# A change to a kernel

A Trainium2 kernel in raw Bass. Each change is traced through the code before it is run; then its result is given, and at the end why.

## The inputs

From the reference program:

~~~python
D_MODEL = 1024
BATCH = 1
SEQ = 1024
DEPTH = 1
DEC_BATCH = 8
DEC_SEQ = 1
PAST_LEN = 256
PAGE_SIZE = 128
N_HEADS = 8
HEAD_DIM = 64
V_DIM = 2 * HEAD_DIM
QK_WIDTH = N_HEADS * 2 * HEAD_DIM
ATTN_WIDTH = N_HEADS * V_DIM
ROPE_THETA = 10000.0
Q_BLOCK = 128
POOL_WINDOWS = (2, 4, 8, 16)
POOL_GROUPS = len(POOL_WINDOWS)
POOL_GROUP_DIM = 128
POOL_WIDTH = POOL_GROUPS * POOL_GROUP_DIM
POOL_OUT_DIM = D_MODEL // POOL_GROUPS
POOL_BUF = max(POOL_WINDOWS) - 1
N_BRANCHES = 2
IN_COLS = 2 * QK_WIDTH + ATTN_WIDTH + POOL_WIDTH + N_BRANCHES * D_MODEL
N_GROUPS = 4
EXPERTS_PER_GROUP = 4
N_EXPERTS = N_GROUPS * EXPERTS_PER_GROUP
TOP_K_IN_GROUP = 2
EXPERT_FF = D_MODEL // 4
LN_EPS = 1e-5
SUBLN_EPS = 1e-5
N_MOD = 6
kernel_name = "hybrid_pool_diffattn_hmoe_decode_step"
~~~

The reference program's inputs, by name, type and shape:

~~~text
x_prompt: float32 [1, 1024, 1024]
x_sample: float32 [8, 1, 1024]
cache_k: float32 [1, 20, 128, 8, 2, 64]
cache_v: float32 [1, 20, 128, 8, 128]
state_pool: float32 [1, 8, 15, 512]
page_table: int32 [8, 2]
c_prompt: float32 [1, 1024]
c_sample: float32 [8, 1024]
w_ada: float32 [1, 1024, 6144]
b_ada: float32 [1, 6144]
w_in: float32 [1, 1024, 5632]
lambda_q1: float32 [1, 64]
lambda_k1: float32 [1, 64]
lambda_q2: float32 [1, 64]
lambda_k2: float32 [1, 64]
subln_g: float32 [1, 128]
w_pool: float32 [1, 4, 128, 256]
pool_scale: float32 [1, 1024]
w_out: float32 [1, 1024, 1024]
ln1_g: float32 [1, 1024]
ln1_b: float32 [1, 1024]
w_group: float32 [1, 1024, 4]
b_group: float32 [1, 4]
w_router: float32 [1, 1024, 16]
b_router: float32 [1, 16]
w_e_gate: float32 [1, 16, 1024, 256]
w_e_up: float32 [1, 16, 1024, 256]
w_e_down: float32 [1, 16, 256, 1024]
ln2_g: float32 [1, 1024]
ln2_b: float32 [1, 1024]
~~~

## The kernel

This version passes the check below. Parts that the changes do not touch are left out, as marked.

~~~python
from contextlib import ExitStack
import numpy as np
import concourse.bass as bass
from concourse import mybir
F32 = mybir.dt.float32
F32R = mybir.dt.float32r
BF16 = mybir.dt.bfloat16
I32 = mybir.dt.int32
U32 = mybir.dt.uint32
ALU = mybir.AluOpType
ACT = mybir.ActivationFunctionType
AX = mybir.AxisListType
P = 128
D = 1024
KC = D // P
SEQ = 1024
NS = 8
T = SEQ + NS
PIECE = T // 3
NT = SEQ // P
# ... lines 21 to 43 left out
for _n, _w in (("ident", 128), ("mask", 128), ("tri", 128), ("half", 2), ("lane", 8), ("delta", 64), ("coef_a", 1), ("coef_b", 1),
# ... lines 45 to 49 left out
def constants():
# ... lines 51 to 55 left out
    put("ident", np.eye(P))
# ... lines 57 to 81 left out
    def __init__(self, sem, per, first=0):
        self.sem, self.per, self.first = sem, per, first
# ... lines 84 to 87 left out
class Again:
    def __init__(self, sem, last):
        self.sem, self.last = sem, last
    def wait(self, eng, value):
        eng.wait_ge(self.sem, self.last + value)
class Chain:
    def __init__(self, eng, sem):
        self.eng, self.sem, self.base, self.n = eng, sem, 0, 0
# ... lines 96 to 99 left out
    def loop(self, start, end, per):
        chain = self
        class _Loop:
# ... lines 103 to 108 left out
            def __exit__(self, *a):
                r = self.cm.__exit__(*a)
                used = chain.n - self.before
                assert used == per or a[0], ("chained instructions in a turn", used)
# ... lines 113 to 118 left out
def _build(nc, ctx, I, O):
    def sb(name, shape, dt):
        return ctx.enter_context(nc.sbuf_tensor(name, shape, dt))
    def sem(name):
        return ctx.enter_context(nc.semaphore(name))
# ... lines 124 to 148 left out
    ident, ones = const("ident"), const("ones")
    S = ctx.enter_context(nc.psum_tensor("S", [P, 2048], F32))
    T0 = ctx.enter_context(nc.psum_tensor("T0", [P, 512], F32))
    AB = ctx.enter_context(nc.psum_tensor("AB", [P, 1024], F32))
    OB = ctx.enter_context(nc.psum_tensor("OB", [P, 512], F32))
    TB = [T0, AB[:, 0:512]]
    PB = AB[:, 512:1024]
    Sb = [S[:, 512 * i:512 * i + 512] for i in range(4)]
# ... lines 157 to 159 left out
    lamt = smp.take(4)
# ... lines 161 to 185 left out
    x_p = I["x_prompt"].rearrange("b s d -> (b s) d")
    x_s = I["x_sample"].rearrange("b s d -> (b s) d")
    w_in = I["w_in"][0].rearrange("(k p) n -> p k n", p=P)
    w_ada = I["w_ada"][0].rearrange("(k p) n -> p k n", p=P)
# ... lines 190 to 195 left out
    ck = I["cache_k"][0].rearrange("n p h m d -> n p h (m d)")
    cv = I["cache_v"][0]
# ... lines 198 to 206 left out
    cossin = f.take(2 * T, 2, T)
    xr = f.take(9 * D, 9, D)
# ... lines 209 to 214 left out
    adaw = [f.take(KC * AW, KC, AW) for _ in range(2)]
    ada_one = f.at - KC * AW
    adaw.append(f.take(KC * AW, KC, AW))
# ... lines 218 to 220 left out
    lamv = f.take(256, 4, 64)
    hs32 = f.take(64, 8, 8)
    NADA = NMOD * D // AW
    EARLY = 8
    CHUNK = [0, 4, 1, 5, 2, 6, 3, 7] + list(range(EARLY, NADA))
    ABUF = [n % 3 for n in range(EARLY)] + [(n - EARLY) % 3 for n in range(EARLY, NADA)]
# ... lines 227 to 230 left out
    def late_turn(n):
        return (n - EARLY) // 3
    r = Pool_(R, NR)
    hT = [r.take(KC * T, KC, T) for _ in range(2)]
    whl = [[r.take(KC * P, KC, P) for _ in range(2)] for _ in range(2)]
    r_heads = r.at
    ld_c = sem("ld_c")
    ld_ada = [sem(f"ld_ada{i}") for i in range(3)]
    ld_x = sem("ld_x")
    ld_small = sem("ld_small")
# ... lines 241 to 243 left out
    cT_done, silu_done, cT_copied = sem("cT_done"), sem("silu_done"), sem("cT_copied")
    modT_done, modT_copied = sem("modT_done"), sem("modT_copied")
# ... lines 246 to 249 left out
    lam_sum = sem("lam_sum")
# ... lines 251 to 282 left out
    state_st = sem("state_st")
# ... lines 284 to 288 left out
    cosT, sinT = cossin[:, 0, :], cossin[:, 1, :]
# ... lines 290 to 300 left out
    assert f.at - 3 * T >= ada_one + KC * AW // 2 - KC * P
    swp = [f.take(PIECE) for _ in range(2)]
    wraw2 = [f.take(KC * P, KC, P) for _ in range(2)]
    wraw = wraw2
    assert f_pool <= f.at - 2 * KC * P and f.at - KC * P <= NF - 1344
# ... lines 306 to 338 left out
    mt32 = [at(a).rearrange("p (k n) -> p k n", k=KC) for a in (0, 1024, 2064)]
# ... lines 340 to 344 left out
    h2T = at(10968).rearrange("p (k n) -> p k n", k=KC)
# ... lines 346 to 349 left out
    wrgv = f.take(KC * 20, KC, 20)
    brg = f.take(20)
    rlv = f.take(180, 9, 20)
    wrg_wide = [F[:, 21240 + 20 * k:21240 + 20 * k + 32] for k in range(KC)]
    lane_sum, lane_sel = [at(7344 + P * i, P) for i in range(2)], at(7600, 20)
    lane_bank = [OB[:, 256 + P * i:256 + P * i + P] for i in range(2)]
    lanes_ready, lanes_copied = Again(pnT_ready.sem, H), Again(w8_done.sem, H)
    assert f.at <= NF - 18 * SLOT_TILES - P
    r3 = Pool_(R, NR)
    wo = [r3.take(KC * D, KC, D) for _ in range(2)]
    r3.at = 2 * KC * T
    mhl = [[r3.take(D, KC, P) for _ in range(2)] for _ in range(3)]
    WB = [AB[:, :], S[:, 0:1024], S[:, 1024:2048]]
    off3 = resum[:, 0:1]
    TABLES = 13
    def at3(n):
        t = NT if n == 0 else n - 1
        return t, NS if n == 0 else P
    wo_landed = [Again(ld_ada[i], 32 * ABUF.count(i)) for i in range(3)] + [Again(swap_landed[i], 64 * 3 * H) for i in range(2)]
    x3_landed, X3 = pool_st, 16 * 4
    off3_done, norm3_done = Again(comb.sem, 8 * H), Again(wt_hi.sem, 10 * H)
# ... lines 371 to 377 stand in the diff
    h2_done = sem("h2_done")
    x1_st, h2_st = [sem(f"x1_st{i}") for i in range(2)], [sem(f"h2_st{i}") for i in range(2)]
    h2T_ready, h2T_copied, rl_ready = sem("h2T_ready"), sem("h2T_copied"), sem("rl_ready")
    x1_ready = sem("x1_ready")
    w12 = sb("w12", [P, 18], F32)
    w1c, w2c = w12[:, 0:9], w12[:, 9:18]
    slot = [sb(f"slot{i}", [P, 9], U32) for i in range(2)]
    idxs = sb("idxs", [P, SLOT_TILES], U32)
    wslot = sb("wslot", [P, SLOT_TILES], F32)
    ws_ready, ws_copied = sem("ws_ready"), sem("ws_copied")
    te = sb("te", [1, 32], I32)
    route_exp, route_exp_done = sem("route_exp"), sem("route_exp_done")
    m_mask, pos_ready, slots_done = sem("m_mask"), sem("pos_ready"), sem("slots_done")
# ... lines 391 to 410 left out
    r3.at = KC * 512 * 4 + 2 * D * 2
    row_hot = r3.take(18 * P, 18, P)
    r3.at = KC * 512 * 2
# ... lines 414 to 419 left out
    raw_g, raw_u = [[at(a, KC * FF).rearrange("p (k n) -> p k n", k=KC) for a in pair] for pair in ((12000, 0), (14048, 2048))]
# ... lines 421 to 427 left out
    gu = [[r4.take(KC * 512, KC, 512) for _ in range(2)] for _ in range(2)]
    dn = [[r4.take(2 * D, 2, D) for _ in range(2)] for _ in range(2)]
    hg = [[r4.take(D, KC, P) for _ in range(2)] for _ in range(2)]
# ... lines 431 to 437 left out
    silu_ok, av_done, avT_ready, avT_hi, avT_lo = sem("silu_ok"), sem("av_done"), sem("avT_ready"), sem("avT_hi"), sem("avT_lo")
    y_copied = sem("y_copied")
    y_st = [sem(f"y_st{i}") for i in range(2)]
    x5 = [at(a + D * i) for a in (12000, 0) for i in range(4)] + [at(14048)]
    ya = [at(4096 + D * i) for i in range(7)] + [at(20192), at(12000)]
    yb, g2s = [at(16096), at(20192)] + [R[:, D * i:D * i + D].bitcast(F32) for i in range(2)], at(13024)
    f = Pool_(F, NF)
    f.at = 11264
    total5 = [f.take(1) for _ in range(3)]
    nmean5 = [f.take(1) for _ in range(3)]
    square5 = [f.take(1) for _ in range(3)]
    rstd5 = [f.take(1) for _ in range(3)]
    aident = f.take(P)
# ... lines 451 to 457 stand in the diff
    mul5, sum5 = Again(h_full, 16), Again(ld_pool, 16)
    square_done, std5, mean_done, total_done = Again(h_hi, 17), Again(h_lo, 16), Again(xT_done, 16), Again(modT_copied, EARLY)
    out_ready, unit5 = Again(ada_done, NADA), Again(uT_copied, 8)
    COLS = (QC, KCOL, VC, GPC, GAC)
    U_CHUNKS = 4
    N_CHUNKS = 5 * H
    def chunk_of(s):
        if s < 3:
            return 0, s
        h, j = divmod(s - 3, 5)
        if h == H - 1:
            return h, 3 + j
        return (h + 1, j) if j < 3 else (h, j)
# ... lines 471 to 478 left out
    PBANK = (PB, TB[1])
    UBANK = (TB[1], TB[1], TB[1], Sb[0])
    POOLBANK = [(TB[0], OB, PB)[n % 3] for n in range(18)] + [(TB[0], OB)[n % 2] for n in range(18, 24)]
    def late_after(n):
        return [EARLY + 2 + n + (n > 5) + (n > 8) + e for e in range(2 if n in (5, 8) else 1)]
    SQBANK = (Sb[1], Sb[3], TB[0])
    SQLAST = (Sb[2], OB, TB[0])
# ... lines 486 to 501 left out
    @block.sync
    def _(sp):
        with nc.allow_non_contiguous_dma(reason="small tables by feature"):
            sp.dma_start(cst[:, :], I["cst"][:, 0:NHELD]).then_inc(ld_c, 16)
            sp.dma_start(crow[0:1, :], I["c_prompt"]).then_inc(ld_c, 16)
            sp.dma_start(crow[1:9, :], I["c_sample"]).then_inc(ld_c, 16)
            def mod_store(n):
                sp.dma_start(mod_d[:, CHUNK[n] * AW:(CHUNK[n] + 1) * AW], modrow[ABUF[n]][0:9, 0:AW]).then_inc(ada_st[ABUF[n]], 16)
            def ada(n):
                b, col = ABUF[n], CHUNK[n] * AW
                if ada_turn(n) > 1:
                    sp.wait_ge(ada_row, max(m for m in range(n) if ABUF[m] == b) + 1)
                if n >= EARLY + 3:
                    mod_store(n - 3)
# ... lines 516 to 542 stand in the diff
                chunk_split(sp, s - 2)
                sp.dma_start(wraw2[s % 2], w_in[:, :, COLS[c] + h * P:COLS[c] + (h + 1) * P]).then_inc(w_landed[s % 2], 16)
            sp.dma_start(stt[0:120, :], I["state_pool"][0].rearrange("b r c -> (b r) c")).then_inc(ld_pool, 16)
            wchunk(UC + P, 1)
            sp.dma_start(wp32, I["w_pool"][0].rearrange("g p n -> p g n")).then_inc(wp_landed, 16)
            for g in range(2, 4):
                w_hi.wait_first(sp, g - 2)
                w_lo.wait_first(sp, g - 2)
                wchunk(UC + g * P, g % 2)
                ada(EARLY + g + 1)
# ... lines 553 to 558 stand in the diff
                if n == EARLY + 14:
                    chunk(1)
            for n in range(NADA - 3, NADA):
                sp.wait_ge(ada_row, n + 1)
                mod_store(n)
            def pages(h, table, landed):
                for n in range(16):
                    sp.dma_start(KV[:, n, :], table[bass.ds(page_of[n], 1), :, h:h + 1, :]
                                 .rearrange("a p h d -> (a p) (h d)")).then_inc(landed, 16)
            def swap(g):
                h, n = kind(g)
                turn = 6 * h + n
                cols = slice((n % 3) * PIECE, (n % 3 + 1) * PIECE)
                dst, src_rows = swp[turn % 2], (q32, k32)[n // 3][:, cols]
                copied(sp, g)
                if turn >= 2:
                    sp.wait_ge(piece_rope.sem, turn - 1)
                for block, source in enumerate((1, 0, 3, 2)):
                    sp.dma_start(dst[32 * block:32 * block + 32, :], src_rows[32 * source:32 * source + 32, :]).then_inc(swap_landed[turn % 2], 16)
# ... lines 578 to 592 left out
            wov = I["w_out"][0].rearrange("(k p) n -> p k n", p=P)
# ... lines 594 to 599 left out
            def columns3(n):
# ... lines 601 to 606 left out
                sp.dma_start(mt32[b][:, 0:heads, 0:rows], mg_d.rearrange("k p n -> p k n")[:, 0:heads, t * P:t * P + rows]).then_inc(m_landed[b].sem, 16)
# ... lines 608 to 614 left out
            def first_w_out():
# ... lines 616 to 619 left out
                table(wrgv[:, :, 0:4], I["w_group"][0].rearrange("(k p) n -> p k n", p=P))
                table(wrgv[:, :, 4:20], I["w_router"][0].rearrange("(k p) n -> p k n", p=P))
                table(row_ids, I["cst"][:, CONST_COLS["row"][0]:CONST_COLS["row"][1]])
                table(brg[:, 0:4], I["b_group"].to_broadcast([P, 4]))
                table(brg[:, 4:20], I["b_router"].to_broadcast([P, 16]))
# ... lines 625 to 633 left out
            def last_tables():
# ... lines 635 to 637 left out
                table(l1b, I["ln1_b"].to_broadcast([P, D]))
# ... lines 639 to 644 left out
                for k, dst, src in ((5, l1g, I["ln1_g"]), (6, sc2b, mod_d[0:1, 4 * D:5 * D]), (7, sh2b, mod_d[0:1, 3 * D:4 * D])):
# ... lines 646 to 695 left out
            sp.dma_start(raw_g[0], I["w_e_gate"][0, 0].rearrange("(k p) n -> p k n", p=P)).then_inc(e_landed[0], 16)
            sp.dma_start(raw_u[0], I["w_e_up"][0, 0].rearrange("(k p) n -> p k n", p=P)).then_inc(e_landed[0], 16)
            for n in range(5, 9):
                rows3(n)
            for b in range(3):
                sp.wait_ge(ada_st[b], 16 * ABUF[EARLY:].count(b))
# ... lines 702 to 709 left out
            def load_gate_up(e, b):
                sp.dma_start(raw_g[b], I["w_e_gate"][0, bass.ds(e, 1)].rearrange("a (k p) n -> p (a k) n", p=P)).then_inc(e_landed[b], 16)
                sp.dma_start(raw_u[b], I["w_e_up"][0, bass.ds(e, 1)].rearrange("a (k p) n -> p (a k) n", p=P)).then_inc(e_landed[b], 16)
            def load_down(e, b):
                sp.dma_start(raw_d[b], I["w_e_down"][0, bass.ds(e, 1)].rearrange("a (k p) n -> p (a k) n", p=P)).then_inc(d_landed[b], 16)
# ... lines 715 to 740 left out
            sp.dma_start(l2g, I["ln2_g"].to_broadcast([P, D])).then_inc(tab5, 16)
            sp.dma_start(l2b, I["ln2_b"].to_broadcast([P, D])).then_inc(tab5, 16)
# ... lines 743 to 750 left out
            for b in range(2):
# ... lines 752 to 755 left out
                for t in range(4 * b, 4 * b + 4):
                    sp.dma_start(x5[t], x1_d[t * P:(t + 1) * P, :]).then_inc(x5_landed[b].sem, 16)
# ... lines 758 to 760 left out
            for t in range(NT + 1):
                out_ready.wait(sp, t + 1)
                sp.dma_start(y_p[t * P:(t + 1) * P, :] if t < NT else y_s, ya[t][0:P if t < NT else NS, :]).then_inc(out_st.sem, 16)
                if t == 2:
                    sp.dma_start(x5[NT][0:NS, :], x1_d[SEQ:T, :]).then_inc(x5_landed[2].sem, 16)
# ... lines 766 to 768 left out
    def _(pe):
        mm, tr = nc.tensor.matmul, nc.tensor.transpose
# ... lines 771 to 774 left out
        pe.wait_ge(ld_c, 48)
        pe.wait_ge(silu_done, 1)
        for k in range(KC):
            last = tr(TB[0][:, 9 * k:9 * k + 9], crow[0:9, k * P:(k + 1) * P], ident[0:9, 0:9])
        last.then_inc(cT_done, 1)
        pe.wait_ge(cT_copied, 1)
        def ada(n, bank):
            pe.wait_ge(ld_ada[ABUF[n]], 32 * ada_turn(n))
            for k in range(KC):
                for j in range(LANES):
                    last = mm(bank[32 * j:32 * j + 9, 0:LW], sTc[:, k, :], adaw[ABUF[n]][:, k, LW * j:LW * j + LW],
                              start=(k == 0), stop=(k == KC - 1), skip_group_check=True)
            last.then_inc(ada_done, 1)
        def modulation(n):
            pe.wait_ge(ada_row, n + 1)
            if n:
                pe.wait_ge(modT_copied, n)
# ... lines 792 to 820 stand in the diff
                pe.wait_ge(late_copied, n - EARLY - 1)
            bank = Sb[2 + n % 2]
            for k in range(KC):
                for j in range(LANES):
                    last = mm(bank[32 * j:32 * j + 9, 0:LW], sTc[:, k, :], adaw[ABUF[n]][:, k, LW * j:LW * j + LW],
                              start=(k == 0), stop=(k == KC - 1), skip_group_check=True)
            last.then_inc(ada_done, 1)
        late(EARLY)
        late(EARLY + 1)
        stage_end(pe, 0)
        def piece(b, s, bank, low):
            x = [t[:, :, s * PIECE:(s + 1) * PIECE] for t in hT]
            for k in range(KC):
                mm(bank[:, 0:PIECE], whl[b][0][:, k, :], x[1][:, k, :], start=(k == 0), stop=False)
                mm(bank[:, 0:PIECE], whl[b][0][:, k, :], x[0][:, k, :], start=False, stop=False)
            low()
            for k in range(KC):
                last = mm(bank[:, 0:PIECE], whl[b][1][:, k, :], x[0][:, k, :], start=False, stop=(k == KC - 1))
            return last
        def state_columns():
            pe.wait_ge(ld_pool, 16)
            for g in range(4):
                last = tr(TB[0][:, 120 * g:120 * g + 120], stt[0:120, g * P:(g + 1) * P], ident[0:120, 0:120])
            last.then_inc(stT_ready, 1)
        def turn_u(g):
# ... lines 846 to 848 left out
            tr(UBANK[g][0:BUF, 0:P], ubuf[g % 2][:, 16 + SEQ - BUF:16 + SEQ], ident)
            tr(UBANK[g][0:NS, P:2 * P], ubuf[g % 2][:, 16 + SEQ:16 + T], ident).then_inc(uT_ready, 1)
# ... lines 851 to 860 left out
        for g in range(4):
            w_hi.wait_first(pe, g)
            for s in range(3):
# ... lines 864 to 866 left out
                piece(g % 2, s, Sb[n % 2], lambda: w_lo.wait_first(pe, g)).then_inc(piece_ready.sem, 1)
# ... lines 868 to 885 left out
        def kv_rows(h, n):
# ... lines 887 to 891 left out
            bank = Sb[1 + 2 * (n % 2)]
            if n < 4:
                rows = (k32, v32)[n // 2]
                for t in range(4):
                    last = tr(bank[:, t * P:(t + 1) * P], rows[:, (4 * (n % 2) + t) * P:(4 * (n % 2) + t + 1) * P], ident)
            else:
                tr(bank[0:NS, 0:P], k32[:, SEQ:T], ident)
                last = tr(bank[0:NS, P:2 * P], v32[:, SEQ:T], ident)
# ... lines 900 to 921 left out
        def turn(h, n):
# ... lines 923 to 938 left out
            for j in range(2):
                for t in range(2):
                    last = tr(TB[0][:, (2 * j + t) * P:(2 * j + t + 1) * P],
                              block_rows(h, 2 * p + t)[:, (2 * g + j) * P:(2 * g + j + 1) * P], ident)
            last.then_inc(t_ready.sem, 1)
        def product(h, n):
# ... lines 945 to 952 left out
            for j in range(2):
                last = mm3(OB[:, 0:256], [v[:, 2 * g + j, :] for v in vhl], [w[:, j, :] for w in wt[n % 2]],
                           start=(g == 0 and j == 0), stop=(g == p and j == 1))
            last.then_inc(pv_done.sem, 1)
        def queries(h):
            kt_copied.wait(pe, h, 4)
            bd_done.wait(pe, h, 0)
            for b in range(2):
                last = mm(Sb[1 + 2 * b], ones, Bd[:, 4 * b:4 * b + 4, :], start=True, stop=True)
# ... lines 962 to 973 left out
        def page_rows(h):
            sT_done.wait(pe, h, 0)
            wt_lo.wait(pe, h, 2)
            for j in range(2):
                tr(TB[0][0:16, j * P:(j + 1) * P], sT[:, j, :], ident)
            mm(TB[0][0:16, PAST:PAST + 1], sE[:, :, :], ones[:, 0:1], start=True, stop=True).then_inc(sT_ready.sem, 1)
        def page_columns(h):
            pn_done.wait(pe, h, 0)
            wt_lo.wait(pe, h, 4)
            for j in range(2):
                tr(TB[0][:, j * 16:j * 16 + 16], ps32[0:16, j * P:(j + 1) * P], ident[0:16, 0:16])
            mm(TB[0][0:NS, 32:33], const("sel")[0:16, :], ps32[0:16, PAST:PAST + 1], start=True, stop=True).then_inc(pnT_ready.sem, 1)
        def page_values(h):
# ... lines 987 to 989 left out
            mm(TB[0][0:NS, 0:P], dgw[0:NS, :], vso, start=True, stop=False, skip_group_check=True)
            for r in range(4):
                for j in range(4):
                    last = mm(TB[0][32 * j:32 * j + NS, 0:P], W8[:, 4 * r + j, :], KV[:, 4 * r + j, :],
                              start=(r == 0 and j > 0), stop=(r == 3), skip_group_check=True)
            last.then_inc(os_ready.sem, 1)
        def sample_columns(h):
            os_copied.wait(pe, h, 0)
            mm(TB[0][:, 0:NS], os32, const("lane"), start=True, stop=True).then_inc(osT_ready.sem, 1)
        def unit(n, k, halves=(0, 1)):
# ... lines 1000 to 1010 left out
            if k == KC - 1:
# ... lines 1012 to 1016 left out
            for q in halves:
                last = mm3(WB[n][0:rows, 512 * q:512 * q + 512], [m[:, k, 0:rows] for m in mhl[n]],
                           [w[:, k, 512 * q:512 * q + 512] for w in wo], start=(k == 0), stop=(k == KC - 1))
            if k == KC - 1:
# ... lines 1021 to 1027 left out
        for h in range(H):
            for i in range(8):
# ... lines 1030 to 1036 left out
                if i == 0:
                    filler()
                    if h:
                        turn(h - 1, 6)
                    kv_rows(h, 0)
                    kv_rows(h, 1)
                    if h:
                        product(h - 1, 6)
                        turn(h - 1, 7)
# ... lines 1046 to 1055 left out
                if i == 1:
                    if h:
                        turn(h - 1, 8)
                    filler()
                    if h:
                        product(h - 1, 8)
                        turn(h - 1, 9)
# ... lines 1063 to 1066 left out
                if i == 2:
                    turn(h, 0)
# ... lines 1069 to 1076 left out
                if i == 4:
                    turn(h, 1)
                    filler()
                    product(h, 1)
                    turn(h, 2)
# ... lines 1082 to 1086 left out
                if i == 6:
                    turn(h, 3)
                    filler()
                    product(h, 3)
                    turn(h, 4)
# ... lines 1092 to 1094 left out
                if i == 7:
                    turn(h, 5)
# ... lines 1097 to 1101 left out
        for n in range(6, 10):
            turn(H - 1, n)
# ... lines 1104 to 1119 left out
        def project(n, q, ks):
# ... lines 1121 to 1125 left out
            for k in ks:
                last = mm3(WB[b][:, 512 * q:512 * q + 512], [m[:, k, :] for m in mhl[b]],
                           [w[:, k, 512 * q:512 * q + 512] for w in wo], start=(k == 0), stop=(k == KC - 1))
            if q == 1 and ks[-1] == KC - 1:
                last.then_inc(wout_ready, 1)
        def turn_rows3(n, c, bank):
# ... lines 1132 to 1136 left out
            for k in range(4 * c, 4 * c + 4):
                last = tr(bank[:, (k % 4) * P:(k % 4) * P + rows], h2t[n % 2][0:rows, k * P:(k + 1) * P], ident[0:rows, 0:rows])
# ... lines 1139 to 1149 left out
        def logits(n):
            t, rows = at3(n)
            lanes_copied.wait(pe, n + 1)
            mm(OB[0:rows, 20 * t:20 * t + 20], lane_sum[n % 2][:, 0:rows], lane_sel, start=True, stop=True, skip_group_check=True).then_inc(rl_ready, 1)
# ... lines 1154 to 1173 left out
        turn_rows3(8, 1, Sb[0])
# ... lines 1175 to 1178 left out
        mm(TB[1][:, 0:160], onesb[:, :], Mb[:, :], start=True, stop=True)
        mm(T0[:, 0:160], trib[:, :], Mb[:, :], start=True, stop=True).then_inc(pos_ready, 1)
        for c in range(2):
            pe.wait_ge(onehots, c + 1)
            for t in range(NT + 1):
                n, rows = 9 * c + t, P if t < NT else NS
                last = mm(OB[:, 0:SLOT_TILES], row_hot[0:rows, n, :], tile_tok[0:rows, n, :], start=(n == 0), stop=(n == 17))
        last.then_inc(idx_ready, 1)
        stage_end(pe, 1)
        def turn_rows(n, b, landed, later):
# ... lines 1189 to 1191 left out
            for k in range(KC):
                last = tr(TB[k // 4][:, (k % 4) * P:(k % 4 + 1) * P], xg[b][:, k * P:(k + 1) * P], ident)
# ... lines 1194 to 1196 left out
        def gate_up(n, b, later):
# ... lines 1198 to 1201 left out
            for q in range(2):
# ... lines 1203 to 1205 left out
                for k in range(4 * q, 4 * q + 4):
                    last = mm3(Sb[b], [x[:, k, :] for x in hg[b]], [w[:, k, :] for w in gu[b]], start=(k == 0), stop=(k == KC - 1))
            last.then_inc(gu_used, 1)
        def turn_act(n, later):
# ... lines 1210 to 1212 left out
            for c in range(2):
                last = tr(PB[:, c * P:(c + 1) * P], av[:, c * P:(c + 1) * P], ident)
            last.then_inc(avT_ready, 1)
        def down(n, b, later):
# ... lines 1217 to 1222 left out
            for q in range(2):
                for c in range(2):
                    last = mm3(Sb[2 + q], [a[:, c, :] for a in aT], [w[:, c, 512 * q:512 * q + 512] for w in dn[b]],
                               start=(c == 0), stop=(c == 1))
            last.then_inc(dn_used, 1)
        def tile4(n, b, landed, before, more=True):
# ... lines 1229 to 1253 left out
        for t in range(NT + 1):
            rows = P if t < NT else NS
            bank = WB[t % 3]
            x5_landed[t // 4].wait(pe, 16 * 4 if t < NT else 16)
# ... lines 1258 to 1263 left out
            for q in range(2):
                cols = slice(512 * q, 512 * q + 512)
                last = mm(bank[0:rows, cols], ident[0:rows, 0:rows], ya[t][0:rows, cols], start=False, stop=True)
            last.then_inc(sum5.sem, 1)
    @block.scalar
    def _(act):
        A = Chain(act, a_chain)
        def sig(ins, event, h, k):
            ins.then_inc(event.sem, 1)
            event.wait(act, h, k)
        def act_(out, in_, func=ACT.Copy, **kw):
            return nc.scalar.activation(out, in_, func, **kw)
        act.wait_ge(ld_c, 48)
        act_(crow[0:9, :], crow[0:9, :], ACT.Silu).then_inc(silu_done, 1)
        def h_hi_part(m):
            act.wait_ge(h_full, m + 1)
            act_(hT[0][:, m // 2, 512 * (m % 2):512 * (m % 2) + 512], h32[m % 2]).then_inc(h_hi, 1)
        def w_split(g):
            act.wait_ge(w_landed[g % 2], 16 * (g // 2 + 1))
            if g >= 2:
                piece_ready.wait_first(act, 3 * (g - 2) + 2)
            act_(whl[g % 2][0], wraw[g % 2]).then_inc(w_hi.sem, 1)
# ... lines 1286 to 1294 stand in the diff
        stage_end(act, 0)
        def pool_operands(g):
            act.wait_ge(wp_landed, 16)
            if g:
                act.wait_ge(pool_ready, 6 * g)
            act_(wpr[0], wp32[:, g, :]).then_inc(pl_hi, 1)
            act.wait_ge(pooled_done, g + 1)
            act_(plr[0], pooled).then_inc(pl_hi, 1)
        def u_rows(g):
            act.wait_ge(uT_ready, g + 1)
            if g:
                act.wait_ge(u_st, 32 * g)
            act_(upo[0:BUF, :], UBANK[g][0:BUF, 0:P]).then_inc(uT_copied, 1)
            act_(uso[0:NS, :], UBANK[g][0:NS, P:2 * P]).then_inc(uT_copied, 1)
# ... lines 1309 to 1323 left out
        def late(n):
            act.wait_ge(ada_done, n + 1)
            if n >= EARLY + 3:
                act.wait_ge(ada_st[ABUF[n]], 16 * late_turn(n))
            for j in range(LANES):
                last = act_(modrow[ABUF[n]][0:9, LW * j:LW * j + LW], Sb[2 + n % 2][32 * j:32 * j + 9, 0:LW])
# ... lines 1330 to 1335 left out
        def take(g):
# ... lines 1337 to 1351 left out
            elif n < 12:
                turn = 3 * h + n - 9
                if turn == 0:
# ... lines 1355 to 1358 left out
                elif turn >= 2:
                    act.wait_ge(gate0_used.sem, turn - 1)
                act_(gate0[turn % 2] if h < H - 1 else q32[:, cols], bank, ACT.Tanh, scale=0.5).then_inc(piece_copied.sem, 1)
# ... lines 1362 to 1365 left out
        def rows(h, n):
# ... lines 1367 to 1373 left out
            if n == 0 and h == 0:
                for b in range(3):
                    act.wait_ge(ada_st[b], 16 * ABUF[EARLY:].count(b))
            bank = Sb[1 + 2 * (n % 2)]
# ... lines 1378 to 1400 left out
        def weights(h, n):
# ... lines 1402 to 1404 left out
            act_(wt[n % 2][0], TB[0][:, :].rearrange("p (a b) -> p a b", a=2)).then_inc(wt_hi.sem, 1)
        def outputs(h, p):
# ... lines 1407 to 1409 left out
            act_(O32[:, 256 * p:256 * p + 256], OB[:, 0:256]).then_inc(o_copied.sem, 1)
# ... lines 1411 to 1422 left out
        def page_exps(h):
            smx_done.wait(act, h, 0)
            act_(ps32[0:16, 0:PAST + 1], TB[0][0:16, 0:PAST + 1], ACT.Exp, scale=SCALE, bias=snm[0:16, :], accum_out=sss[0:16, :]).then_inc(sexp_done.sem, 1)
        def sample_rows(h):
            os_ready.wait(act, h, 0)
            for j in range(4):
                last = act_(os32[32 * j:32 * j + NS, :], TB[0][32 * j:32 * j + NS, 0:P])
            last.then_inc(os_copied.sem, 1)
        def sample_columns(h):
            osT_ready.wait(act, h, 0)
            act_(O32[:, SEQ:T], TB[0][:, 0:NS]).then_inc(osT_copied.sem, 1)
# ... lines 1434 to 1438 left out
        def merged_hi(n):
            rows = at3(n)[1]
            m_landed[n].wait(act, 16)
# ... lines 1442 to 1448 left out
        late(EARLY)
        late(EARLY + 1)
        w_split(1)
        for g in range(4):
            if 1 <= g < 3:
                w_split(g + 1)
# ... lines 1455 to 1457 left out
            for s in range(3):
                n = 3 * g + s
                piece_ready.wait_first(act, n)
                act_(ubuf[g % 2][:, 16 + s * PIECE:16 + (s + 1) * PIECE], Sb[n % 2][:, 0:PIECE]).then_inc(piece_copied.sem, 1)
# ... lines 1462 to 1574 left out
        def tile3(n):
            m_landed[n % 3].wait(act, 16 * (n // 3 + 1))
# ... lines 1577 to 1670 left out
        columns(8, 1, Sb[0])
# ... lines 1672 to 1685 left out
        def silu4(n, b, later):
# ... lines 1687 to 1689 left out
            act_(silu, Sb[b][:, 0:FF], ACT.Silu).then_inc(silu_ok, 1)
# ... lines 1691 to 1702 left out
        def rows_hi(n, b):
            for q in range(2):
                act.wait_ge(xgT_ready, n * 2 + (q + 1))
                act_(hg[b][0][:, 4 * q:4 * q + 4, :], TB[q][:, :].rearrange("p (a b) -> p a b", a=4)).then_inc(hg_hi, 1)
# ... lines 1707 to 1712 left out
        def tile4(n, b, i, before, more=True):
# ... lines 1714 to 1758 left out
    def _(dve):
        V = Chain(dve, v_chain)
        TT, TS, STT = nc.vector.tensor_tensor, nc.vector.tensor_scalar, nc.vector.scalar_tensor_tensor
# ... lines 1762 to 1764 left out
        def mark(ins, semaphore, value):
            ins.then_inc(semaphore, 1)
            dve.wait_ge(semaphore, value)
        def rsum(out, in_):
            return nc.vector.tensor_reduce(out, in_, AX.X, ALU.add)
        def rmax(out, in_):
            return nc.vector.tensor_reduce(out, in_, AX.X, ALU.max)
        dve.wait_ge(ld_c, 48)
        V(nc.vector.tensor_copy(maskb[:, :], const("mask")))
        V(nc.vector.tensor_copy(identb[:, :], ident))
        V(nc.vector.tensor_copy(trib[:, :], const("tri")))
        V(nc.vector.tensor_copy(onesb[:, :], ones))
        dve.wait_ge(cT_done, 1)
        nc.vector.tensor_copy(sTc, TB[0][:, 0:72].rearrange("p (a b) -> p a b", a=8)).then_inc(cT_copied, 1)
        def h_part(m):
            dve.wait_ge(xT_done, m + 1)
            if m >= 2:
                dve.wait_ge(h_lo, m - 1)
            mark(TS(h32[m % 2], TB[m % 2][:, :], modT[:, 8 + m // 2, 0:1], modT[:, m // 2, 0:1], ALU.mult, ALU.add), h_full, m + 1)
        def ada_sum(n, bank):
            dve.wait_ge(ada_done, n + 1)
            for j in range(LANES):
                cols = slice(LW * j, LW * j + LW)
                last = TT(modrow[ABUF[n]][0:9, cols], bank[32 * j:32 * j + 9, 0:LW], badab[ABUF[n]][0:9, cols], ALU.add)
            mark(last, ada_row, n + 1)
        def mod_columns(n):
            c = CHUNK[n]
# ... lines 1792 to 1814 stand in the diff
        V(TT(coef, const("coef_b"), neglam, ALU.mult))
        V(TT(coef, coef, const("coef_a"), ALU.add))
        V(TS(sublng, sublng, (1.0 - LAM_INIT) * 0.5, None, ALU.mult))
        V(TS(pscale, pscale, 0.5, None, ALU.mult))
        dve.wait_ge(h_hi, 17)
        V(TT(hT[1][:, :, SEQ:T], hs32, hT[0][:, :, SEQ:T].bitcast(F32), ALU.subtract))
        stage_end(dve, 0)
        V(nc.vector.memset(ubuf[0][:, 0:16], 0.0))
        V(nc.vector.memset(ubuf[1][:, 0:16], 0.0))
        V(nc.vector.memset(sA[:, 0:16], 0.0))
        V(nc.vector.memset(sB[:, 0:16], 0.0))
        dve.wait_ge(stT_ready, 1)
        mark(nc.vector.tensor_copy(stall, TB[0][:, 0:480].rearrange("p (g n) -> p g n", g=4)), stT_copied, 1)
        def pooled_rows(g, win):
# ... lines 1829 to 1833 left out
                V(TT(dst[:, 16:16 + SEQ], cur[:, 16:16 + SEQ], cur[:, 16 - w:16 - w + SEQ], ALU.add))
                cur = dst
            V(TT(cur[:, 16:32], cur[:, 16:32], const("corr")[:, 16 * g:16 * g + 16], ALU.mult))
            V(STT(out=pooled[:, 0:SEQ], in0=cur[:, 16:16 + SEQ], scalar=1.0 / win, in1=ub[:, 16:16 + SEQ], op0=ALU.mult, op1=ALU.subtract))
            V(rsum(ssum, stall[:, g, :].rearrange("p (b r) -> p b r", b=NS)[:, :, 16 - win:BUF]))
            us = ub[:, 16 + SEQ:16 + T]
            V(TT(ssum, ssum, us, ALU.add))
            mark(STT(out=pooled[:, SEQ:T], in0=ssum, scalar=1.0 / win, in1=us, op0=ALU.mult, op1=ALU.subtract), pooled_done, g + 1)
            dve.wait_ge(pl_hi, 2 * g + 1)
            mark(TT(wpr[1], wp32[:, g, :], wpr[0].bitcast(F32), ALU.subtract), pool_split, 2 * g + 1)
            dve.wait_ge(pl_hi, 2 * g + 2)
            mark(TT(plr[1], pooled, plr[0].bitcast(F32), ALU.subtract), pool_split, 2 * g + 2)
        for g, win in enumerate(WIN):
            pooled_rows(g, win)
# ... lines 1848 to 1853 stand in the diff
            V(TT(rows, rows, cosT[:, cols], ALU.mult))
            V(TT(other, other, sinT[:, cols], ALU.mult))
            TT(rows, rows, other, ALU.add).then_inc(piece_rope.sem, 1)
        def operands_qk(h):
            piece_rope.wait(dve, h, 5)
            V(nc.vector.tensor_copy(qs, q32[:, SEQ:T]))
            V(nc.vector.tensor_copy(ks, k32[:, SEQ:T]))
            qk_hi.wait(dve, h, 0)
            V(STT(out=qhl[1], in0=q32[:, 0:SEQ], scalar=SCALE, in1=qhl[0].bitcast(F32), op0=ALU.mult, op1=ALU.subtract))
            TT(khl[1], k32[:, 0:SEQ], khl[0].bitcast(F32), ALU.subtract).then_inc(qk_lo.sem, 1)
        def operands_v(h):
            v_hi.wait(dve, h, 0)
            TT(vhl[1], vt32, vhl[0].bitcast(F32), ALU.subtract).then_inc(v_lo.sem, 1)
        def sample_queries(h):
            if h == 0:
                dve.wait_ge(u_st, 16 * 8)
                for b in range(3):
                    dve.wait_ge(ada_st[b], 16 * ABUF[EARLY:].count(b))
                V(nc.vector.memset(os32, 0.0))
            TT(Bd, ident.rearrange("p (o f) -> p o f", o=1).to_broadcast([P, 8, P]),
# ... lines 1874 to 1897 left out
        def weights(h, n):
            wt_hi.wait(dve, h, n)
            TT(wt[n % 2][1], TB[0][:, :].rearrange("p (a b) -> p a b", a=2), wt[n % 2][0].bitcast(F32), ALU.subtract).then_inc(wt_lo.sem, 1)
        def page_products(h):
            qbc_ready.wait(dve, h, 0)
            dve.wait_ge(k_landed, (h + 1) * 256)
            for q in range(2):
                kv = KV[:, 8 * q:8 * q + 8, :].rearrange("p (b j) f -> p b j f", j=2)
                qb = Sb[1 + 2 * q].rearrange("p (b o f) -> p b o f", b=4, o=1).to_broadcast([P, 4, 2, P])
                TT(kv, kv, qb, ALU.mult).then_inc(qbc_used.sem, 1)
        def page_scores(h):
            qbc_used.wait(dve, h, 1)
            for j in range(PAGES):
                V(rsum(sT[:, j, :].rearrange("p (b m) -> p b m", m=2),
# ... lines 1912 to 1915 left out
        def page_max(h):
            sT_ready.wait(dve, h, 0)
            V(rmax(snm[0:16, :], TB[0][0:16, 0:PAST + 1]))
# ... lines 1919 to 1924 left out
        def page_columns(h):
            pnT_ready.wait(dve, h, 0)
            V(rsum(wsum.rearrange("p j b -> p (j b)"), TB[0][:, 0:32].rearrange("p (n m) -> p n m", m=2)))
# ... lines 1928 to 1930 left out
            TS(dgw[0:NS, :], ident[0:NS, 0:NS], TB[0][0:NS, 32:33], None, ALU.mult).then_inc(w8_done.sem, 1)
        def pool_gate(h, k):
            turn = 3 * h + k
# ... lines 1934 to 1937 left out
            STT(out=poolc[:, cols], in0=gate0[turn % 2] if h < H - 1 else q32[:, cols], scalar=1.0, in1=poolc[:, cols], op0=ALU.add, op1=ALU.mult).then_inc(gate0_used.sem, 1)
# ... lines 1939 to 1949 left out
        def tables3():
# ... lines 1951 to 1956 left out
            V(TT(lane_sel, ident[:, 0:20], ident[:, 32:52], ALU.add))
            for j in range(2, 4):
                V(TT(lane_sel, lane_sel, ident[:, 32 * j:32 * j + 20], ALU.add))
# ... lines 1960 to 1973 left out
        def ropes(h, i):
            for g in step_pieces(h, i):
                if kind(g)[1] < 6:
                    rope(g)
# ... lines 1978 to 1986 left out
        for g in range(6):
            rope(g)
# ... lines 1989 to 2063 left out
        def sums3(n):
# ... lines 2065 to 2067 left out
            mark(STT(out=y, in0=(g1b if n else g1s)[0:rows, :], scalar=1.0, in1=WB[n % 3][0:rows, :], op0=ALU.add, op1=ALU.mult), wout_used, n + 1)
# ... lines 2069 to 2074 left out
            mark(nc.vector.bn_aggr(mv[0:rows, :], stat[0:rows, :, :].rearrange("p a b -> p (a b)")), var_done, n + 1)
# ... lines 2076 to 2080 left out
        def affine3(n):
# ... lines 2082 to 2087 left out
            mark(TT(x, x, l1b[0:rows, :], ALU.add), x1_ready, n + 1)
# ... lines 2089 to 2096 left out
        def shifted3(n):
            b, rows = n % 2, at3(n)[1]
            mark(TT(h2t[b][0:rows, :], h2t[b][0:rows, :], (sh2b if n else sh2s)[0:rows, :], ALU.add), h2_done, n + 1)
# ... lines 2100 to 2110 left out
        V(TT(rlv[:, 0:NT, :], OB[:, 0:20 * NT].rearrange("p (t n) -> p t n", t=NT),
             brg.rearrange("p (o n) -> p o n", o=1).to_broadcast([P, NT, 20]), ALU.add))
        V(TT(rlv[0:NS, NT, :], OB[0:NS, 20 * NT:20 * NT + 20], brg[0:NS, :], ALU.add))
# ... lines 2114 to 2124 left out
        mark(TT(rt36[1], gl, bc(r9[0], 4), ALU.subtract), route_exp, 1)
# ... lines 2126 to 2129 left out
        V(rsum(esel, M1.rearrange("p t (g e) -> p t e g", g=4)))
        first_max(esel, r9[2], oh2, oh1)
        V(STT(out=esel, in0=oh1, scalar=-BIG, in1=esel, op0=ALU.mult, op1=ALU.add))
        first_max(esel, r9[3], slotf[:, :, 0:4], oh2)
        mark(TT(r9[3], r9[3], r9[2], ALU.subtract), route_exp, 2)
# ... lines 2135 to 2137 left out
        mark(TT(Mb[:, :].rearrange("p (e j) -> p j e", e=16)[:, 1:10, :], M12, bc(const("valid"), 16), ALU.mult), m_mask, 1)
# ... lines 2139 to 2141 left out
        V(scan(pref, segs, TB[1][:, 0:160], 0.0, ALU.mult, ALU.add))
# ... lines 2143 to 2151 left out
        V(rsum(slot2[:, 0, :], M1))
        V(rsum(slot2[:, 1, :], M2))
# ... lines 2154 to 2161 left out
        for c in range(2):
# ... lines 2163 to 2165 left out
            mark(TT(tile_tok[:, half, :], tile_hot[:, half, :].bitcast(F32), tokens, ALU.mult), onehots, c + 1)
        dve.wait_ge(route_exp_done, 2)
        V(rsum(r9[0], rt36[0]))
# ... lines 2169 to 2174 left out
        mark(nc.vector.tensor_copy(idxs[:, :], OB[:, 0:SLOT_TILES]), slots_done, 1)
# ... lines 2176 to 2179 left out
        V(rsum(te32, tef))
# ... lines 2181 to 2189 left out
        def gated(n, b, later):
# ... lines 2191 to 2193 left out
            TT(av, silu, Sb[b][:, FF:2 * FF], ALU.mult).then_inc(av_done, 1)
# ... lines 2195 to 2197 left out
        def rows_lo(n, b):
            for q in range(2):
                dve.wait_ge(hg_hi, n * 2 + (q + 1))
                TT(hg[b][1][:, 4 * q:4 * q + 4, :], TB[q][:, :].rearrange("p (a b) -> p a b", a=4),
# ... lines 2202 to 2206 left out
        def tile4(n, b, before, more=True):
# ... lines 2208 to 2217 left out
        mark(nc.vector.tensor_copy(wslot[:, :], PB[:, 0:SLOT_TILES]), ws_copied, 1)
# ... lines 2219 to 2228 left out
        TS(aident, ident, ALPHA, None, ALU.mult).then_inc(unit5.sem, 1)
# ... lines 2230 to 2257 left out
            if t <= NT:
                gated5(t)
            if t >= 2:
                affine5(t - 2)
            if 1 <= t <= NT + 1:
                mean5(t - 1)
                centred5(t - 1)
    @block.gpsimd
    def _(pool):
        def w_rest(g):
            pool.wait_ge(w_landed[g % 2], 16 * (g // 2 + 1))
            w_hi.wait_first(pool, g)
            nc.gpsimd.tensor_tensor(whl[g % 2][1], wraw[g % 2], whl[g % 2][0].bitcast(F32), ALU.subtract).then_inc(w_lo.sem, 1)
        for m in range(16):
# ... lines 2272 to 2279 stand in the diff
            b = ABUF[n]
            pool.wait_ge(late_copied, n - EARLY + 1)
            pool.wait_ge(ld_ada[b], 32 * ada_turn(n))
            nc.gpsimd.tensor_tensor(modrow[b][0:9, 0:AW], modrow[b][0:9, 0:AW], badab[b][0:9, 0:AW], ALU.add).then_inc(ada_row, 1)
        def chunk_rest(c):
# ... lines 2285 to 2290 stand in the diff
        for n in range(12):
            if n in (3, 6):
                w_rest(n // 3 + 1)
            for m in late_after(n):
                late(m)
            if n == 9:
                chunk_rest(0)
        for c in range(1, 5):
            chunk_rest(c)
        def gather(n, b, tile, later):
            if later:
                pool.wait_ge(xgT_ready, n * 2 - 2)
                apart(pool)
            nc.gpsimd.indirect_dma_start(
# ... lines 2305 to 2340 left out
def kernel(**inputs):
# ... lines 2342 to 2345 left out
    cst, rope = constants()
    for name in INS + ["cst", "rope"]:
        a = np.ascontiguousarray(cst if name == "cst" else rope if name == "rope" else inputs[name])
        arrays[f"in_{name}"] = a
        ins[name] = nc.dram_tensor(f"in_{name}", a.shape, mybir.dt.from_np(a.dtype), kind="ExternalInput").ap()
# ... lines 2351 to 2354 left out
~~~

## The check

Each version is built for the chip and then run in the instruction-level simulator with its race detector on. The run must end, and the outputs must be finite and agree with the reference within bounds. A version can fail by a data race, a semaphore race, a deadlock, NaN or inf, wrong values, a read of memory that it has not written, or a refusal by the build. The simulator fills memory that was never written with NaN and refuses most reads of bytes that still belong to an earlier tile.

## Change 1, to the kernel above

~~~diff
--- before.py
+++ after.py
@@ -371,7 +371,7 @@
     mb_hi, mb_lo = Again(v_hi.sem, H), Again(bd_done.sem, H)
     wo_hi, wo_lo = sem("wo_hi"), sem("wo_lo")
     tab_landed = sem("tab_landed")
-    m_landed = [Again(sem(f"m_landed{i}"), 0) for i in range(2)] + [Again(state_st, 16)]
+    m_landed = [Again(sem(f"m_landed{i}"), 0) for i in range(2)] + [Again(state_st, 32)]
     m_hi, m_lo = sem("m_hi"), sem("m_lo")
     wout_ready, wout_used = sem("wout_ready"), sem("wout_used")
     var_done, std_done = sem("var_done"), sem("std_done")
@@ -451,7 +451,7 @@
     assert f.at <= 12000
     f.at = f_tables
     g2b, l2g, l2b = [f.take(D) for _ in range(3)]
-    x5_landed = [Again(ld_c, 48), Again(ld_x, 16 * 9), Again(ld_small, 16 * 8)]
+    x5_landed = [Again(ld_c, 48), Again(ld_x, 16 * 9), Again(ld_small, 16 * 7)]
     y5_landed = [Again(s_, 16 * (SLOT_TILES // 2)) for s_ in xg_landed] + [Again(sem(f"y5_landed{i}"), 0) for i in range(2, NT + 1)]
     out_st = Again(stT_ready, 1)
     tab5 = sem("tab5")
@@ -516,27 +516,27 @@
                 sp.dma_start(adaw[b], w_ada[:, :, col:col + AW]).then_inc(ld_ada[b], 16)
                 sp.dma_start(badab[b][0:9, 0:AW], I["b_ada"][:, col:col + AW].to_broadcast([9, AW])).then_inc(ld_ada[b], 16)
             ada(0)
-            ada(1)
             for t in range(NT):
                 sp.dma_start(xr[:, t, :], x_p[t * P:(t + 1) * P, :]).then_inc(ld_x, 16)
                 if t == 3:
-                    ada(2)
+                    ada(1)
             sp.dma_start(xr[0:NS, NT, :], x_s).then_inc(ld_x, 16)
-            for n in range(3, EARLY):
+            for n in range(2, 5):
                 ada(n)
-            sp.dma_start(cossin, I["rope"]).then_inc(ld_small, 16)
             sp.dma_start(sublng, I["subln_g"][0].rearrange("(p o) -> p o", o=1)).then_inc(ld_small, 16)
             sp.dma_start(pscale, I["pool_scale"][0].rearrange("(k p) -> p k", p=P)).then_inc(ld_small, 16)
             sp.dma_start(pt[:, :], I["page_table"].rearrange("b j -> (b j)").rearrange("(o n) -> o n", o=1)).then_inc(ld_small, 16)
             for m, name in enumerate(("lambda_q1", "lambda_k1", "lambda_q2", "lambda_k2")):
                 sp.dma_start(lamv[:, m, :], I[name].to_broadcast([P, 64])).then_inc(ld_small, 16)
+            for n in range(5, EARLY):
+                ada(n)
             def wchunk(col, b):
                 sp.dma_start(wraw[b], w_in[:, :, bass.ds(col, P)]).then_inc(w_landed[b], 16)
             wchunk(UC, 0)
             ada(EARLY)
             ada(EARLY + 1)
             ada(EARLY + 2)
-            sp.wait_ge(ld_small, 16 * 8)
+            sp.wait_ge(ld_small, 16 * 7)
             stage_end(sp, 0)
             def chunk(s):
                 h, c = chunk_of(s)
@@ -553,6 +553,7 @@
             for n in range(EARLY + 5, NADA):
                 ada(n)
                 if n == EARLY + 7:
+                    sp.dma_start(cossin, I["rope"]).then_inc(state_st, 16)
                     sp.dma_start(O[7][0, :, 0:BUF - 1, :], I["state_pool"][0, :, 1:BUF, :]).then_inc(state_st, 16)
                 if n == EARLY + 10:
                     chunk(0)
@@ -792,29 +793,35 @@
             for q in range(2):
                 last = tr(OB[:, 9 * q:9 * q + 9], modrow[n % 3][0:9, q * P:(q + 1) * P], ident[0:9, 0:9])
             last.then_inc(modT_done, 1)
-        def x_columns(q):
-            for m in range(4 * q, 4 * q + 4):
+        def x_columns(p):
+            for m in (2 * p, 2 * p + 1):
                 if m == 0:
                     pe.wait_ge(ld_x, 16 * 9)
                 if m >= 2:
                     pe.wait_ge(h_full, m - 1)
                 for t in range(4):
-                    last = tr(TB[m % 2][:, t * P:(t + 1) * P], xr[:, 4 * (m % 2) + t, (m // 2) * P:(m // 2 + 1) * P], ident)
+                    last = tr(TB[m % 2][:, t * P:(t + 1) * P], xr[:, 4 * (m % 2) + t, p * P:(p + 1) * P], ident)
                 last.then_inc(xT_done, 1)
-        for n in range(EARLY):
+        ada(0, Sb[0])
+        ada(1, Sb[1])
+        modulation(0)
+        modulation(1)
+        x_columns(0)
+        pe.wait_ge(modT_copied, 2)
+        for k in range(KC):
+            last = tr(OB[:, 64 + NS * k:64 + NS * k + NS], xr[0:NS, NT, k * P:(k + 1) * P], ident[0:NS, 0:NS])
+        last.then_inc(cT_done, 1)
+        for n in range(2, EARLY):
             if n >= 4:
                 pe.wait_ge(ada_row, n - 3)
             ada(n, Sb[n % 4])
-            if n >= 1:
-                modulation(n - 1)
-            if n >= 2 and n % 2 == 0:
-                x_columns(n // 2 - 1)
-            if n == 4:
-                for k in range(KC):
-                    last = tr(OB[:, 64 + NS * k:64 + NS * k + NS], xr[0:NS, NT, k * P:(k + 1) * P], ident[0:NS, 0:NS])
-                last.then_inc(cT_done, 1)
-        modulation(EARLY - 1)
-        x_columns(EARLY // 2 - 1)
+            if n % 2 == 0:
+                x_columns(n - 1)
+                modulation(n)
+            else:
+                modulation(n)
+                x_columns(n - 1)
+        x_columns(EARLY - 1)
         def late(n):
             pe.wait_ge(ld_ada[ABUF[n]], 32 * ada_turn(n))
             if n >= EARLY + 2:
@@ -1286,9 +1293,9 @@
         for m in range(16):
             h_hi_part(m)
             if m == 11:
+                w_split(0)
                 act.wait_ge(lam_sum, 1)
                 act_(lamt[:, 0:2], lamt[:, 2:4], ACT.Exp).then_inc(lam_exp, 1)
-                w_split(0)
         act.wait_ge(hs_ready, 1)
         act_(hT[0][:, :, SEQ:T], hs32).then_inc(h_hi, 1)
         act.wait_ge(h_hi, 17)
@@ -1792,23 +1799,30 @@
             dve.wait_ge(modT_done, n + 1)
             mark(TS(modT[:, 2 * c:2 * c + 2, :], OB[:, 0:18].rearrange("p (a b) -> p a b", a=2), 1.0 if c >= 4 else 0.0, None, ALU.add),
                  modT_copied, n + 1)
-        for n in range(EARLY):
+        ada_sum(0, Sb[0])
+        ada_sum(1, Sb[1])
+        mod_columns(0)
+        mod_columns(1)
+        h_part(0)
+        h_part(1)
+        for n in range(2, EARLY):
             ada_sum(n, Sb[n % 4])
-            if n >= 1:
-                mod_columns(n - 1)
-            if n >= 2 and n % 2 == 0:
-                for m in range(2 * n - 4, 2 * n):
-                    h_part(m)
-        dve.wait_ge(ld_small, 16 * 8)
-        V(TT(lamv[:, 0, :], lamv[:, 0, :], lamv[:, 1, :], ALU.mult))
-        V(TT(lamv[:, 1, :], lamv[:, 2, :], lamv[:, 3, :], ALU.mult))
-        mark(rsum(lamt[:, 2:4], lamv[:, 0:2, :]), lam_sum, 1)
-        mod_columns(EARLY - 1)
+            if n % 2:
+                mod_columns(n)
+            for m in (2 * n - 2, 2 * n - 1):
+                h_part(m)
+            if n % 2 == 0:
+                mod_columns(n)
+            if n == 6:
+                dve.wait_ge(ld_small, 16 * 7)
+                V(TT(lamv[:, 0, :], lamv[:, 0, :], lamv[:, 1, :], ALU.mult))
+                V(TT(lamv[:, 1, :], lamv[:, 2, :], lamv[:, 3, :], ALU.mult))
+                mark(rsum(lamt[:, 2:4], lamv[:, 0:2, :]), lam_sum, 1)
         dve.wait_ge(cT_done, 2)
         V(TT(hs32, OB[:, 64:128].rearrange("p (k b) -> p k b", k=8), modT[:, 8:16, 1:9], ALU.mult))
-        for m in range(12, 16):
-            h_part(m)
         mark(TT(hs32, hs32, modT[:, 0:8, 1:9], ALU.add), hs_ready, 1)
+        h_part(14)
+        h_part(15)
         dve.wait_ge(lam_exp, 1)
         V(TT(neglam, lamt[:, 1:2], lamt[:, 0:1], ALU.subtract))
         V(TS(neglam, neglam, LAM_INIT, None, ALU.subtract))
@@ -1848,6 +1862,8 @@
         def rope(g):
             h, n = kind(g)
             turn = 6 * h + n
+            if turn == 0:
+                dve.wait_ge(state_st, 32)
             cols = slice((n % 3) * PIECE, (n % 3 + 1) * PIECE)
             rows, other = (q32, k32)[n // 3][:, cols], swp[turn % 2]
             dve.wait_ge(swap_landed[turn % 2], 64 * (turn // 2 + 1))
@@ -2272,8 +2288,6 @@
             cols = slice(512 * (m % 2), 512 * (m % 2) + 512)
             pool.wait_ge(h_hi, m + 1)
             nc.gpsimd.tensor_tensor(hT[1][:, m // 2, cols], h32[m % 2], hT[0][:, m // 2, cols].bitcast(F32), ALU.subtract).then_inc(h_lo, 1)
-            if m == 11:
-                w_rest(0)
         pool.wait_ge(h_lo, 16)
         stage_end(pool, 0)
         def late(n):
@@ -2285,6 +2299,7 @@
             pool.wait_ge(w_landed[c % 2], raw_landed(c))
             pool.wait_ge(w_hi.sem, U_CHUNKS + c + 1)
             nc.gpsimd.tensor_tensor(whl[c % 2][1], wraw2[c % 2], whl[c % 2][0].bitcast(F32), ALU.subtract).then_inc(w_lo.sem, 1)
+        w_rest(0)
         late(EARLY)
         late(EARLY + 1)
         w_rest(1)
~~~

### Trace

1. Hunks, in order.
 - `m_landed[2]` base on `state_st` goes from 16 to 32.
 - `x5_landed[2]` base on `ld_small` goes from 16·8 to 16·7.
 - SP start: `ada(1)` moves after x tile 3, `ada(2..4)` after x, then seven small loads, then `ada(5..7)`; the `ld_small` wait becomes 16·7.
 - SP late: `cossin` is loaded at n == EARLY+7 on `state_st`.
 - PE: `x_columns` becomes eight pairs; the loop is reordered; the sample transposes (OB 64:128) move forward.
 - ACT: `w_split(0)` goes before the `lam_sum` wait.
 - DVE: reordered `ada_sum`, `mod_columns`, `h_part`, lambda sums and `hs32`.
 - DVE `rope`: `wait_ge(state_st, 32)` at turn 0.
 - Pool: `w_rest(0)` moves from m == 11 to after `stage_end`.

2. Semaphore totals. `ld_small`: sublng, pscale, pt and four lambdas make 7 DMAs, 112. SP and DVE wait 16·7. `x5_landed[2]` adds one x5 load with base 112 and wait 16, total 128. This agrees. `state_st`: cossin 16 plus the O[7] store 16 gives 32, and the first `mt32[2]` load makes 48 = 32 + 16. Two DMAs in flight share `state_st`, and the Trainium skill warns that an intermediate value says nothing about either; the only printed waits are for the full 32 and beyond, so neither can be stood in for by the other. Could the `mt32` increment meet the rope wait early? It follows the heads' outputs, which follow rope 0. No.

3. Does anything read `cossin` before it lands? The printed readers are in `rope`: `cosT[:, cols]`, `sinT[:, cols]`. The DVE calls `for g in range(6): rope(g)` first, and g = 0 should give h = 0, n = 0, turn 0; `kind` is left out. Later ropes are behind it in the DVE queue. Does SP reach the load without needing rope? It is issued at n = 15 of `for n in range(EARLY + 5, NADA)`, before `chunk(0)` at n = 18 and before any swap, which rope already awaits. No cycle. The bytes `f.take(2 * T, 2, T)` were held from an early load until the ropes in the passing order, so nothing else can have been using them in that interval.

4. PE and DVE, first trips. PE: `ada(0, Sb[0])`, `ada(1, Sb[1])`, `modulation(0)` waits ada_row 1, `modulation(1)` waits ada_row 2 and modT_copied 1. DVE: ada_sum 0, ada_sum 1, mod_columns 0 (modT_done 1), mod_columns 1. Each wait is met by an earlier item of the other list. PE `x_columns(0)`: m = 0 waits `ld_x` 144; TB[0] was freed by `cT_copied`; m = 1 writes TB[1], not used before. DVE h_part 0 and 1 wait xT_done 1 and 2.

5. Sample transposes to OB 64:128. Does the DVE still read this bank? PE first has `wait_ge(modT_copied, 2)`, so both column copies are complete. The next OB read is mod_columns(2), waiting modT_done 3, which PE raises after these transposes in its program order, and the skill says matmuls complete in order. Later modulations write OB 0:18 only. A `first_mm` there clears bits, not data, so 64:128 survives. `hs32` waits `cT_done` 2 and comes after mod_columns(7); PE then writes only TB, with the Sb banks later. No collision.

6. Are the modT columns ready for each h_part? CHUNK is 0,4,1,5,2,6,3,7, and mod_columns(n) fills columns 2c and 2c+1. h_part(m) reads m//2 and 8 + m//2.
 - m 0–3: columns 0,1,8,9, chunks 0 and 4, rows n = 0,1: done before the loop.
 - n = 3: mod_columns(3) precedes h_part 4,5 (columns 2 and 10, chunks 1 and 5, rows 2 and 3). Done.
 - n = 4: h_part 6,7 uses columns 3, 11. Done.
 - n = 5: h_part 8,9 uses chunks 2, 6, rows 4, 5. Done.
 - n = 7: h_part 12,13 uses chunks 3, 7, rows 6, 7. Done; 14 and 15 use the same chunks.
 Each column write is a `mark`, so the DVE waits for its completion.

7. Middle and last trips for deadlock. n = 2: PE ada(2), x_columns(1) (m = 2 waits h_full 1, m = 3 waits 2), modulation(2) (ada_row 3). DVE: ada_sum(2), h_part 2,3 (xT_done 3, 4), mod_columns(2). The orders match. n = 3: PE ada, modulation, x_columns(2); DVE ada_sum, mod_columns, h_part 4,5. They match. n = 7: PE modulation(7), x_columns(6), x_columns(7), where m = 14 waits h_full 13 and m = 15 waits 14; the DVE gives these in n = 7, then makes hs32, then h_part 14 and 15. x pairs p = 0..7 give xT_done 16.

8. Buffer reuse of the early chunks. ada(4) overwrites Sb[0] after ada_row 1; in general n waits n−3, covering bank n−4. ada_sum(n) overwrites modrow[n%3], read by modulation(n−3); the DVE has awaited modT_done n by then. SP ada(3..7) waits ada_row 1..5, each coming from chunks already issued. `late(EARLY)` takes Sb[2] and Sb[3]: modulation(7) waited ada_row 8, so ada_sum 6 and 7 have finished.

9. ACT at m = 11: `w_split(0)` needs w_landed[0] 16. SP issues `wchunk(UC, 0)` after ada(7), needing ada_row 5, and h_full 12 already comes after ada_sum(6). No dependence on ACT remains. Next is lam_sum 1: the DVE makes it in trip 6 after h_part 11, needing 112 on `ld_small`, issued before ada(5). ACT then continues with h_hi 13; h_part(13) waits h_lo 12, which Pool makes from h_hi 12, raised before ACT stalls. The `lam_exp` wait comes after h_part(15), and ACT passes the Exp before h_hi_part(12). No circle.

10. hs32: TT under V, then a `mark` add, ahead of h_part 14. ACT reads it after `hs_ready`, once m = 15 is through. h_hi 17 and h_lo 16 are unchanged, so the `Again` bases on h_full, h_hi, h_lo, xT_done and modT_copied hold.

11. `w_rest(0)` after the stage end: it reads wraw[0] and whl[0][0] after w_landed[0] 16 and `w_hi.wait_first(pool, 0)`. Could wraw[0] be refilled first? For g = 2 SP has `w_lo.wait_first(sp, g - 2)`, which is this operation. Could whl[0][0] be rewritten? w_split(2) waits `piece_ready` 3, and piece waits w_lo. PE passes stage_end before piece, so the later w_lo stalls no engine that Pool needs. `stage_end` itself is left out; no printed line ties it to w_lo. Both operands are SBUF, legal for Pool.

12. Weighing: every reordered wait is met by an earlier item, and the counts agree. The riskiest new access is the DVE's read of `cossin`, loaded late, closed by `dve.wait_ge(state_st, 32)` at turn 0. What remains open is an unseen wait on `ld_small` or `state_st` with an old constant. The forecast is a pass.

Verdict before the run: it passes the check (chance of passing: 89 in 100).

### Result

The version passed the check. It also gave the right result on a Trainium2 chip.

## Why change 1 passed

A near version failed with a data race:

~~~text
PsumBankConflict: PSUM bank conflict (core 0): PE WRITE(OB) and the earlier DVE READ(OB) both use PSUM bank 7, partitions 0-31, and nothing orders them: the earlier instruction is DVE instruction #15 and engine PE is only synchronized with DVE instructions through #14.
Prior Instruction I-12245 : DVE TensorScalarPtr wait:S[modT_done]>=2 out=[dt.float32@sm_set+87:[[272, 128], [1, 18]]] in=[dt.float32@OB_set:[[512, 128], [1, 18]], 1] op0=AluOpType.add reverse0=False op1=AluOpType.bypass reverse1=False apply_transpose=False is_tensor_scalar_addr=False is_scalar_tensor_tensor=False is_tensor_tensor_scan=False negate_second_output=False  update:S[modT_copied]++1
[cut]
~~~

From that version to this one:

~~~diff
--- before.py
+++ after.py
@@ -808,4 +808,5 @@
         modulation(1)
         x_columns(0)
+        pe.wait_ge(modT_copied, 2)
         for k in range(KC):
             last = tr(OB[:, 64 + NS * k:64 + NS * k + NS], xr[0:NS, NT, k * P:(k + 1) * P], ident[0:NS, 0:NS])
~~~

The fragile place is the early move of the eight sample transposes into OB 64:128. `mod_columns(1)` reads OB 0:18, the same PSUM bank. `pe.wait_ge(modT_copied, 2)` holds PE until that read completes.

Without the line, PE's last proof about the DVE is the `modT_copied` 1 awaited in `modulation(1)`. `x_columns(0)` adds nothing, because its m is 0 and 1 and `h_full` is awaited only for m >= 2. The near version's message names this pair: PE WRITE(OB) against DVE instruction #15, which waits `modT_done` 2 and increments `modT_copied`, with PE synchronized only through #14. The inserted wait is the only differing line.

The rule comes from the message and the PSUM page: two engines on one bank and quadrant collide even at disjoint columns.

In the kernel before the change, the transposes stood after `x_columns(1)` at n == 4. Its m = 7 waited `h_full` 6, given by `h_part(5)`, which follows `mod_columns(3)`, so the preceding OB read was already complete.

After the transposes, `mod_columns(2)` cannot read OB before `modT_done` 3, which PE raises later. The later `modulation` transposes write columns 0:18, leaving 64:128 for `hs32`.

The trace in hindsight. Step 5 decided it: it asked whether the DVE still read OB and closed the question with `modT_copied` 2, the line whose absence made the near version race.

Step 8 says "`late(EARLY)` takes Sb[2] and Sb[3]"; with `bank = Sb[2 + n % 2]`, `late(8)` takes Sb[2] and `late(9)` takes Sb[3]. Its closing wait, `ada_row` 8, holds for both.

Steps 3 and 11 rested partly on left-out code: `kind`, the F layout around `cossin`, and `stage_end`. The pass settles, for the simulator, the doubt about unseen waits with old constants on `ld_small` or `state_st`. The same version gave the right result on the chip.

To carry over. When PE writes are moved earlier into a PSUM bank that another engine reads at other columns, recheck which wait now proves the last read complete; waits that the old position inherited from intervening work may be gone.
